# A change to a kernel

A Trainium2 kernel in Tile. Each change is traced through the code before it is run; then its result is given, and at the end why.

## The inputs

From the reference program:

~~~python
D_MODEL = 1024
BATCH = 1
SEQ = 1024
DEPTH = 2
CHUNK = 64
SB_HEADS = 8
SB_HEAD_DIM = D_MODEL // 16
SB_WIDTH = SB_HEADS * SB_HEAD_DIM
SB_BLOCK = 128
HG_HEAD_DIM = D_MODEL // 8
HG_HEADS = 4
HG_WIDTH = HG_HEADS * HG_HEAD_DIM
HG_CHUNK = CHUNK // 4
MIX_WIDTH = SB_WIDTH + HG_WIDTH
IN_WIDTH = 3 * SB_WIDTH + 4 * HG_WIDTH
SPLIT_POINTS = (SB_WIDTH, 2 * SB_WIDTH, 3 * SB_WIDTH,
                3 * SB_WIDTH + HG_WIDTH, 3 * SB_WIDTH + 2 * HG_WIDTH,
                3 * SB_WIDTH + 3 * HG_WIDTH)
CONV_WIDTH = 31
D_FF = 4 * D_MODEL
N_AB = (DEPTH + 1) // 2
N_CONV = DEPTH // 2
RMS_EPS = 1e-6
LN_EPS = 1e-5
kernel_name = "hybrid_stickbreak_hgrn2_conformer_trunk"
_first_inputs = setup_inputs
_narrow_inputs = setup_inputs
~~~

The reference program's inputs, by name, type and shape:

~~~text
x: float32 [1, 1024, 1024]
norm_mix_g: float32 [2, 1024]
norm_ffn_g: float32 [2, 1024]
w_in_ab: float32 [1, 1024, 3584]
w_out_ab: float32 [1, 1024, 1024]
hg_lb_logits: float32 [3, 512]
hg_norm_g: float32 [1, 4, 128]
conv_w_glu: float32 [1, 1024, 2048]
conv_b_glu: float32 [1, 2048]
conv_w_dw: float32 [1, 31, 1024]
conv_b_dw: float32 [1, 1024]
conv_ln_g: float32 [1, 1024]
conv_ln_b: float32 [1, 1024]
conv_w_pw: float32 [1, 1024, 1024]
conv_b_pw: float32 [1, 1024]
w_ff1: float32 [2, 1024, 4096]
w_ff2: float32 [2, 4096, 1024]
final_norm_g: float32 [1024]
~~~

## The kernel

This version passes the check below. Parts that the changes do not touch are left out, as marked.

~~~python
from contextlib import ExitStack
import concourse.bass as bass
import concourse.tile as tile
from concourse import mybir
from concourse.masks import make_identity
from concourse._compat import with_exitstack
F32 = mybir.dt.float32
F32R = mybir.dt.float32r
BF16 = mybir.dt.bfloat16
AF = mybir.ActivationFunctionType
ALU = mybir.AluOpType
PSUM = bass.MemoryType.PSUM
P = 128
D = 1024
T = 1024
H = 512
KT = D // P
# ... lines 18 to 24 stand in the diff
V_BGLU, V_DW, V_BDW, V_LNG, V_LNB, V_BPW, V_FIN = 48, 64, 312, 320, 328, 336, 344
NV = 352
@with_exitstack
def kernel_body(
    ctx: ExitStack,
    tc: tile.TileContext,
    xT: bass.AP,
    vecs: bass.AP,
    w_in: bass.AP,
    w_out: bass.AP,
    w_glu: bass.AP,
    w_pw: bass.AP,
    w_ff1: bass.AP,
    w_ff2: bass.AP,
    out: bass.AP,
):
    nc = tc.nc
    PE, ACT, DVE, POOL = nc.tensor, nc.scalar, nc.vector, nc.gpsimd
    const = ctx.enter_context(tc.tile_pool(name="const", bufs=1))
    wp = ctx.enter_context(tc.tile_pool(name="wp", bufs=3))
    up = ctx.enter_context(tc.tile_pool(name="up", bufs=16))
    hx = ctx.enter_context(tc.tile_pool(name="hx", bufs=2 * KT))
    tp = ctx.enter_context(tc.tile_pool(name="tp", bufs=2))
    pm = ctx.enter_context(tc.tile_pool(name="pm", bufs=2, space=PSUM))
    vec = const.tile([P, NV], F32, name="vec")
    nc.scalar.dma_start(vec, vecs)
    ident = const.tile([P, P], F32, name="ident")
    make_identity(nc, ident)
    ones = const.tile([P, P], F32, name="ones")
    DVE.memset(ones, 1.0)
    nhalf = const.tile([P, 4], F32, name="nhalf")
    POOL.memset(nhalf, -0.5)
    o_dram = [tc.dram_tile([P, T], F32, name=f"o_dram{i}") for i in range(KT)]
    def panel(src, n):
        raw = wp.tile([P, KT * P], F32, tag="wraw", name="wraw", bufs=2)
        nc.sync.dma_start(raw[:, :n], src)
        hl = wp.tile([P, 2, KT * P], F32R, tag="whl", name="whl")
        with tc.high_priority(offset=PRIO):
            ACT.activation(hl[:, 0, :n], raw[:, :n], AF.Copy)
            DVE.tensor_tensor(hl[:, 1, :n], raw[:, :n], hl[:, 0, :n].bitcast(F32), ALU.subtract)
        return hl
    def gemm(ps, hl, mov, koff=0, start=True, stop=True):
        n = len(mov)
        for k in range(n):
            c = slice((k + koff) * P, (k + koff + 1) * P)
            hi, lo = mov[k]
            PE.matmul(ps, hl[:, 0, c], hi, start=start and k == 0, stop=False)
            PE.matmul(ps, hl[:, 0, c], lo, start=False, stop=False)
            PE.matmul(ps, hl[:, 1, c], hi, start=False, stop=stop and k == n - 1)
    def stats(pool, tag, src, count, eps, dst):
        ps = pool.tile([P, H], F32, tag=tag, name="st")
        for c in range(4):
            PE.matmul(ps[:, 2 * c:2 * c + 2], src[:, c * P:(c + 1) * P], ones[:, 0:2],
                      start=True, stop=True, skip_group_check=True)
        m = tp.tile([P, 4], F32, tag="st_m", name="st_m")
        DVE.tensor_scalar(m, ps[:, 0:8:2], 1.0 / count, eps, ALU.mult, ALU.add)
        r = tp.tile([P, 4], F32, tag="st_r", name="st_r")
        POOL.tensor_tensor(r, m, nhalf, ALU.pow)
        t = tp.tile([P, 4], F32, tag="st_t", name="st_t")
        DVE.tensor_tensor(t, r, r, ALU.mult)
        DVE.tensor_tensor(t, t, m, ALU.mult)
        DVE.tensor_scalar(t, t, -0.5, 1.5, ALU.mult, ALU.add)
        DVE.tensor_tensor(r, r, t, ALU.mult)
        pb = pool.tile([P, H], F32, tag=tag, name="stb")
        for c in range(4):
            dg = tp.tile([P, P], F32, tag="st_dg", name="st_dg")
            DVE.tensor_scalar(dg, ident, r[:, c:c + 1], None, ALU.mult)
            PE.matmul(pb[:, c * P:(c + 1) * P], ones, dg, start=True, stop=True, skip_group_check=True)
        ACT.activation(dst, pb, AF.Copy)
    def colsum_sq(src, each=None):
        acc = tp.tile([P, H], F32, tag="acc", name="acc", bufs=1)
        for k in range(KT):
            x = src(k)
            if each is not None:
                each(k, x)
            if k == 0:
                ACT.activation(acc, x, AF.Square)
            else:
                sq = tp.tile([P, H], F32, tag="sq", name="sq")
                ACT.activation(sq, x, AF.Square)
                DVE.tensor_tensor(acc, acc, sq, ALU.add)
        return acc
    def split(t, x):
        ACT.activation(t[:, 0], x, AF.Copy)
        DVE.tensor_tensor(t[:, 1], x, t[:, 0].bitcast(F32), ALU.subtract)
    def utile(name):
        return up.tile([P, 2, H], F32R, tag="u", name=name)
    def parts(ts):
        return [(t[:, 0], t[:, 1]) for t in ts]
    def htile(name):
        return hx.tile([P, H], F32, tag="hx", name=name)
    def scaled(src, gcol, r):
        us = []
        for k in range(KT):
            t = tp.tile([P, H], F32, tag="sq", name="un")
            DVE.scalar_tensor_tensor(t, src(k), vec[:, gcol + k:gcol + k + 1], r, ALU.mult, ALU.mult)
            us.append(utile("u"))
            split(us[k], t)
        return parts(us)
# ... lines 124 to 137 stand in the diff
    mx = wk.tile([P, 4], F32, name="lbmx")
    ex = wk.tile([P, 3, 4], F32, name="lbex")
    DVE.tensor_tensor(mx, lg[:, 0], lg[:, 1], ALU.max)
    DVE.tensor_tensor(mx, mx, lg[:, 2], ALU.max)
    for r in range(3):
        DVE.tensor_tensor(ex[:, r], lg[:, r], mx, ALU.subtract)
    ACT.activation(ex, ex, AF.Exp)
    DVE.tensor_tensor(mx, ex[:, 0], ex[:, 1], ALU.add)
    DVE.tensor_tensor(mx, mx, ex[:, 2], ALU.add)
    DVE.reciprocal(mx, mx)
    DVE.tensor_tensor(lb, ex[:, 0], mx, ALU.mult)
    DVE.tensor_scalar(lbc, lb, -1.0, 1.0, ALU.mult, ALU.add)
    identb = wk.tile([P, P], BF16, name="identb")
    DVE.tensor_copy(identb, ident)
    negm = wk.tile([P, P], BF16, name="negm")
    POOL.memset(negm, 0.0)
    POOL.affine_select(negm, negm, pattern=[[-1, P]], compare_op=ALU.is_gt, fill=-1e30,
                       base=0, channel_multiplier=1)
    cmask = wk.tile([P, P], F32, name="cmask")
    POOL.memset(cmask, 1.0)
    POOL.affine_select(cmask, cmask, pattern=[[1, P]], compare_op=ALU.is_ge, fill=0.0,
                       base=0, channel_multiplier=-1)
    cm = cmask.rearrange("p (b s) -> p b s", s=32)
# ... lines 161 to 323 stand in the diff
                ACT.activation(sT[b:b + s, :, b + s:b + 2 * s], z[b:b + s, :, b + s:b + 2 * s], AF.Copy)
# ... lines 325 to 364 stand in the diff
    def o_out(k, hf):
        def put(t):
            nc.scalar.dma_start(o_dram[k][:, hf * H:(hf + 1) * H], t)
        return put
    def load_o(hf, ks):
        us = {}
        for k in ks:
            raw = wp.tile([P, KT * P], F32, tag="wraw", name="oraw", bufs=2)
            nc.scalar.dma_start(raw[:, :H], o_dram[k][:, hf * H:(hf + 1) * H])
            us[k] = utile("ou")
            split(us[k], raw[:, :H])
        return us
    def project(w, u, hf, bias=None):
        for n in range(KT):
            hl = panel(w[n], D)
            ps = pm.tile([P, H], F32, tag="mm", name="mm")
            gemm(ps, hl, u)
            d = hs(hf)(n)
            with tc.high_priority(offset=PRIO):
                if bias is None:
                    DVE.tensor_tensor(d, d, ps, ALU.add)
                else:
                    DVE.scalar_tensor_tensor(d, ps, vec[:, bias + n:bias + n + 1], d, ALU.add, ALU.add)
    def load_x(hf):
# ... lines 389 to 431 stand in the diff
    cv = ctx.enter_context(tc.tile_pool(name="cv", bufs=1))
    pm2 = ctx.enter_context(tc.tile_pool(name="pm2", bufs=1, space=PSUM))
    def mm():
        return pm2.tile([P, H], F32, tag="mm2", name="mm2", bufs=4)
    def rt():
        return tq.tile([P, H], F32, tag="rbc", name="rbc", bufs=2)
    def norm(hf, gcol):
        r = rt()
        stats(pm2, "st", colsum_sq(hs(hf)), D, 1e-6, r)
        return scaled(hs(hf), gcol, r)
    def mlp_norm(layer, hf):
        return norm(hf, V_FFN + 8 * layer)
    def mlp(layer, hf, u):
        for f0 in range(0, FT, GF):
            hid = []
            for f in range(f0, f0 + GF):
                hl = panel(w_ff1[layer, f], D)
                ps = mm()
                gemm(ps, hl, u)
                with tc.high_priority(offset=PRIO):
                    t = tq.tile([P, H], F32, tag="relu", name="relu")
                    ACT.activation(t, ps, AF.Relu)
                    hh = hid_p.tile([P, 2, H], F32R, tag="hid", name="hid")
                    ACT.activation(hh[:, 0], t, AF.Square)
                    s = tq.tile([P, H], F32, tag="sqr", name="sqr")
                    ACT.activation(s, t, AF.Square)
                    DVE.tensor_tensor(hh[:, 1], s, hh[:, 0].bitcast(F32), ALU.subtract)
                hid.append(hh)
                yield
            for n in range(KT):
                hl = panel(w_ff2[layer, n, :, f0 * P:(f0 + GF) * P], GF * P)
                ps = mm()
                gemm(ps, hl, parts(hid))
                d = hs(hf)(n)
                with tc.high_priority(offset=PRIO):
                    DVE.tensor_tensor(d, d, ps, ALU.add)
                yield
    halo = cv.tile([P, KT, HALO], F32, name="halo")
    def glu(hf, u, c):
        hl = panel(w_glu[KT + c], D)
        pg = pm.tile([P, H], F32, tag="mm", name="pg")
        gemm(pg, hl, u)
        hl = panel(w_glu[c], D)
        pa = pm.tile([P, H], F32, tag="mm", name="pa")
        gemm(pa, hl, u)
        a = cv.tile([P, HALO + H], F32, tag="ay", name="a", bufs=9)
        tg = tq.tile([P, H], F32, tag="tg", name="tg", bufs=1)
        with tc.high_priority(offset=PRIO):
            ACT.activation(tg, pg, AF.Sigmoid, bias=vec[:, V_BGLU + KT + c:V_BGLU + KT + c + 1])
            DVE.scalar_tensor_tensor(a[:, HALO:], pa, vec[:, V_BGLU + c:V_BGLU + c + 1], tg, ALU.add, ALU.mult)
            if hf == 0:
                POOL.memset(a[:, :HALO], 0.0)
                POOL.tensor_copy(halo[:, c], a[:, H:H + HALO])
            else:
                POOL.tensor_copy(a[:, :HALO], halo[:, c])
        return a
    def conv(a, c):
        y = cv.tile([P, HALO + H], F32, tag="ay", name="y", bufs=9)
        y = y[:, :H]
        w = lambda j: vec[:, V_DW + c * NTAP + j:V_DW + c * NTAP + j + 1]
        DVE.tensor_scalar(y, a[:, 0:H], w(0), vec[:, V_BDW + c:V_BDW + c + 1], ALU.mult, ALU.add)
        for j in range(1, NTAP):
            DVE.scalar_tensor_tensor(y, a[:, j:j + H], w(j), y, ALU.mult, ALU.add)
        return y
    def ln_silu(ys):
        acc = tp.tile([P, H], F32, tag="acc", name="lacc", bufs=1)
        DVE.tensor_tensor(acc, ys[0], ys[1], ALU.add)
        for c in range(2, KT):
            DVE.tensor_tensor(acc, acc, ys[c], ALU.add)
        ps = pm2.tile([P, H], F32, tag="st", name="mean")
        PE.matmul(ps, ones, acc, start=True, stop=True)
        mu = tp.tile([P, H], F32, tag="sq", name="mu")
        ACT.activation(mu, ps, AF.Copy, scale=1.0 / D)
        for c in range(KT):
            DVE.tensor_tensor(ys[c], ys[c], mu, ALU.subtract)
        r = rt()
        stats(pm2, "st", colsum_sq(lambda c: ys[c]), D, 1e-5, r)
        res = []
        for c in range(KT):
            DVE.tensor_tensor(ys[c], ys[c], r, ALU.mult)
            DVE.tensor_scalar(ys[c], ys[c], vec[:, V_LNG + c:V_LNG + c + 1],
                              vec[:, V_LNB + c:V_LNB + c + 1], ALU.mult, ALU.add)
            sg = tp.tile([P, H], F32, tag="sq", name="sg")
            ACT.activation(sg, ys[c], AF.Sigmoid)
            DVE.tensor_tensor(sg, ys[c], sg, ALU.mult)
            res.append(utile("cu"))
            split(res[c], sg)
        return parts(res)
    def pw(cu, hf):
        project(w_pw, cu, hf, V_BPW)
    def final(hf):
        r = rt()
        src = hs(hf)
        stats(pm2, "st", colsum_sq(src), D, 1e-6, r)
        for k in range(KT):
            o = tq.tile([P, H], F32, tag="sqr", name="fo")
            DVE.scalar_tensor_tensor(o, src(k), vec[:, V_FIN + k:V_FIN + k + 1], r, ALU.mult, ALU.mult)
            nc.scalar.dma_start(out[:, k, hf * H:(hf + 1) * H], o)
    def steps(gen, n=None):
        for _ in range(n if n is not None else 1000):
            if next(gen, gen) is gen:
                break
    def glu_conv(hf, u, gen, skip):
        ys = []
        for c in range(KT):
            a = glu(hf, u, c)
            ys.append(conv(a, c))
            if c >= skip:
                steps(gen, 4)
        steps(gen, 4 * skip)
        return ys
    ua = mlp_norm(0, 0)
    project(w_out, ou[1], 1)
    m = mlp(0, 0, ua)
    steps(m, 16)
    ub = mlp_norm(0, 1)
    steps(m)
    ug = norm(0, V_MIX + 8)
    m = mlp(0, 1, ub)
    steps(m, 8)
    ys = glu_conv(0, ug, m, 0)
    cu = ln_silu(ys)
    steps(m)
    ug = norm(1, V_MIX + 8)
# ... lines 556 to 560 left out
    steps(m, 24)
    pw(cu, 1)
    ub = mlp_norm(1, 1)
    steps(m)
    final(0)
    m = mlp(1, 1, ub)
    steps(m)
# ... lines 568 to 572 left out
def _cols(v):
    import numpy as np
    return np.ascontiguousarray(v.reshape(-1, P).T)
def layout(inputs):
# ... lines 577 to 579 left out
    for hd in range(8):
        qk = [np.arange(64) + 64 * hd, np.arange(64) + 512 + 64 * hd]
        cols += qk if hd % 2 == 0 else qk[::-1]
    cols = np.concatenate(cols + [np.arange(512) + c for c in (1024, 2048, 1536, 2560, 3072)])
    dw = a["conv_w_dw"][0].T.reshape(KT, P, NTAP).transpose(1, 0, 2).reshape(P, KT * NTAP)
# ... lines 585 to 588 left out
    return {
        "xT": np.ascontiguousarray(a["x"][0].T.reshape(KT, P, T).transpose(1, 0, 2)),
        "vecs": np.ascontiguousarray(vecs),
        "w_in": _panels(a["w_in_ab"][0][:, cols]),
        "w_out": _panels(a["w_out_ab"][0]),
# ... lines 594 to 598 left out
def kernel(**inputs):
# ... lines 600 to 606 left out
    args = [nc.dram_tensor(k, v.shape, _mybir.dt.from_np(v.dtype), kind="ExternalInput").ap()
            for k, v in arrays.items()]
    args.append(nc.dram_tensor("outT", (P, KT, T), F32, kind="ExternalOutput").ap())
# ... lines 610 to 613 left out
    return np.ascontiguousarray(got.transpose(2, 1, 0).reshape(1, T, D))
~~~

## The check

Each version is built for the chip and then run in the instruction-level simulator with its race detector on. The run must end, and the outputs must be finite and agree with the reference within bounds. A version can fail by a data race, a semaphore race, a deadlock, NaN or inf, wrong values, a read of memory that it has not written, or a refusal by the build. The simulator fills memory that was never written with NaN and refuses most reads of bytes that still belong to an earlier tile. Tile gives a tile its slot at its first write; tiles of one tag take their slots in the order in which the code first writes them, while other ready work may be reordered; a deadlock over slots is found when the kernel is built.

## Change 1, to the kernel above

~~~diff
--- before.py
+++ after.py
@@ -18,7 +18,6 @@
 FT = 32
 NTAP = 31
 HALO = NTAP - 1
-WT = 1
 GF = 8
 PRIO = 400
 V_MIX, V_FFN, V_LB, V_HGN = 0, 16, 32, 44
@@ -124,14 +123,23 @@
     s1 = ctx.enter_context(ExitStack())
     wk = s1.enter_context(tc.tile_pool(name="wk", bufs=1))
     pz = s1.enter_context(tc.tile_pool(name="pz", bufs=2, space=PSUM))
-    u0 = []
+    xs = [[htile("xk") for _ in range(KT)] for _ in range(2)]
     for hf in range(2):
-        xs = [htile("xk") for _ in range(KT)]
         for k in range(KT):
-            (nc.scalar if k % 2 else nc.sync).dma_start(xs[k], xT[:, k, hf * H:(hf + 1) * H])
-        rm = wk.tile([P, H], F32, tag="ot", name="rm", bufs=2)
-        stats(pz, "tr", colsum_sq(lambda k: xs[k]), D, 1e-6, rm)
-        u0.append(scaled(lambda k: xs[k], V_MIX, rm))
+            nc.sync.dma_start(xs[hf][k], xT[:, k, hf * H:(hf + 1) * H])
+    us = []
+    for k in range(KT):
+        us.append(utile("u"))
+        g = vec[:, V_MIX + k:V_MIX + k + 1]
+        with tc.high_priority(offset=PRIO):
+            ACT.activation(us[k][:, 0], xs[0][k], AF.Copy, scale=g)
+            DVE.scalar_tensor_tensor(us[k][:, 1], xs[0][k], g, us[k][:, 0].bitcast(F32), ALU.mult, ALU.subtract)
+    u0 = [parts(us), None]
+    rm0 = wk.tile([P, H], F32, name="rm0")
+    stats(pz, "tr", colsum_sq(lambda k: xs[0][k]), D, 1e-6, rm0)
+    rm1 = wk.tile([P, H], F32, tag="ot", name="rm1", bufs=2)
+    stats(pz, "tr", colsum_sq(lambda k: xs[1][k]), D, 1e-6, rm1)
+    u0[1] = scaled(lambda k: xs[1][k], V_MIX, rm1)
     lg = vec[:, V_LB:V_LB + 12].rearrange("p (r h) -> p r h", r=3)
     lb = const.tile([P, 4], F32, name="lb")
     lbc = const.tile([P, 4], F32, name="lbc")
@@ -161,163 +169,182 @@
     POOL.affine_select(cm, cm, pattern=[[-32, 4], [0, 32]], compare_op=ALU.is_ge,
                        fill=0.0, base=0, channel_multiplier=1)
     N_QK, N_V, N_F, N_Q, N_I, N_G = 0, 8, 12, 16, 20, 24
+    wl = {}
+    def w_panel(n):
+        if n not in wl:
+            wl[n] = panel(w_in[n], D)
+        return wl[n]
+    def proj(n, hf, copy=False):
+        ps = pm.tile([P, H], F32, tag="mm", name="mm")
+        gemm(ps, w_panel(n), u0[hf])
+        if hf and not copy:
+            return ps
+        raw = wk.tile([P, H], F32, tag="raw", name="raw", bufs=2)
+        with tc.high_priority(offset=PRIO):
+            if hf:
+                ACT.activation(raw, ps, AF.Copy)
+            else:
+                DVE.tensor_tensor(raw, ps, rm0, ALU.mult)
+        return raw
     kl = wk.tile([P, T], F32R, name="kl")
-    vh = {}
-    def v_proj(pr):
-        hl = panel(w_in[N_V + pr], D)
-        for h in range(2):
-            vh[2 * pr + h] = wk.tile([P, KT, P], F32R, tag="vh", name="vh", bufs=3)
-        for hf in range(2):
-            ps = pm.tile([P, H], F32, tag="mm", name="mm")
-            gemm(ps, hl, u0[hf])
-            raw = wk.tile([P, H], F32, tag="raw", name="raw", bufs=2)
-            with tc.high_priority(offset=PRIO):
-                ACT.activation(raw, ps, AF.Copy)
-            pt = pz.tile([P, 4, P], F32, tag="tr", name="vtr")
-            for c in range(4):
-                PE.transpose(pt[:, c], raw[:, c * P:(c + 1) * P], ident)
-            for h in range(2):
-                dst = vh[2 * pr + h][:, 4 * hf:4 * hf + 4]
-                hi, lo = dst[:, :, 64 * h:64 * h + 64], dst[:, :, 64 - 64 * h:128 - 64 * h]
-                src = pt[:, :, 64 * h:64 * h + 64]
-                ACT.activation(hi, src, AF.Copy)
-                DVE.tensor_tensor(lo, src, hi.bitcast(F32), ALU.subtract)
-    def qk_proj(hd):
-        qs = wk.tile([P, T], F32R, tag="qs", name="qs", bufs=2)
-        kd = wk.tile([P, T], F32R, tag="kd", name="kd", bufs=2)
+    qs, kd, vn, vh = {}, {}, {}, {}
+    def v_proj(pr, hf):
+        if hf == 0:
+            vn[pr] = wk.tile([P, KT, P], F32, tag="vn", name="vn")
+        raw = proj(N_V + pr, hf, copy=True)
+        pt = pz.tile([P, 4, P], F32, tag="tr", name="vtr")
+        for c in range(4):
+            PE.transpose(pt[:, c], raw[:, c * P:(c + 1) * P], ident)
+        ACT.activation(vn[pr][:, 4 * hf:4 * hf + 4], pt, AF.Copy)
+    def qk_proj(hd, hf):
+        if hf == 0:
+            kd[hd] = wk.tile([P, T], F32R, tag="kd", name="kd", bufs=2)
+        qs[hd, hf] = wk.tile([P, H], F32R, tag="qs", name="qs", bufs=3)
         a, b = (slice(0, 64), slice(64, 128)) if hd % 2 == 0 else (slice(64, 128), slice(0, 64))
-        hl = panel(w_in[N_QK + hd], D)
-        for hf in range(2):
-            tk = slice(hf * H, (hf + 1) * H)
-            ps = pm.tile([P, H], F32, tag="mm", name="mm")
-            gemm(ps, hl, u0[hf])
-            with tc.high_priority(offset=PRIO):
-                ACT.activation(kd[b, tk], ps[b], AF.Copy)
-                ACT.activation(qs[a, tk], ps[a], AF.Copy)
-                DVE.tensor_tensor(kl[a, tk], ps[b], kd[b, tk].bitcast(F32), ALU.subtract)
-                DVE.tensor_tensor(qs[b, tk], ps[a], qs[a, tk].bitcast(F32), ALU.subtract)
-            nc.gpsimd.dma_start(kd[a, tk], kd[b, tk])
-        return qs, kd
-    def attn(hd, hf, qs, kd):
+        tk = slice(hf * H, (hf + 1) * H)
+        ps = proj(N_QK + hd, hf)
+        with tc.high_priority(offset=PRIO):
+            ACT.activation(kd[hd][b, tk], ps[b], AF.Copy)
+            ACT.activation(qs[hd, hf][a], ps[a], AF.Copy)
+            DVE.tensor_tensor(kl[a, tk], ps[b], kd[hd][b, tk].bitcast(F32), ALU.subtract)
+            DVE.tensor_tensor(qs[hd, hf][b], ps[a], qs[hd, hf][a].bitcast(F32), ALU.subtract)
+        nc.gpsimd.dma_start(kd[hd][a, tk], kd[hd][b, tk])
+    def v_split(hd):
+        h = hd % 2
+        vh[hd] = wk.tile([P, KT, P], F32R, tag="vh", name="vh", bufs=2)
+        hi, lo = vh[hd][:, :, 64 * h:64 * h + 64], vh[hd][:, :, 64 - 64 * h:128 - 64 * h]
+        src = vn[hd // 2][:, :, 64 * h:64 * h + 64]
+        ACT.activation(hi, src, AF.Copy)
+        DVE.tensor_tensor(lo, src, hi.bitcast(F32), ALU.subtract)
+    def attn(hd, hf):
         rows = slice(0, 64) if hd % 2 == 0 else slice(64, 128)
         other = slice(64, 128) if hd % 2 == 0 else slice(0, 64)
-        ot = wk.tile([P, H], F32, tag="ot", name="ot", bufs=2)
-        av = pz.tile([P, H], F32, tag="av", name="av")
+        live = {}
+        def weights(i):
+            nk = (i + 1) * P
+            be = wk.tile([P, T], F32, tag="be", name="be", bufs=3)
+            ke = wk.tile([P, T], F32, tag="ke", name="ke", bufs=2)
+            q = slice((i % 4) * P, (i % 4 + 1) * P)
+            for c0 in range(0, nk, H):
+                w = min(H, nk - c0)
+                z = pz.tile([P, H], F32, tag="z", name="z")
+                PE.matmul(z[:, :w], qs[hd, hf][:, q], kd[hd][:, c0:c0 + w], start=True, stop=False)
+                if c0 + w == nk:
+                    PE.matmul(z[:, w - P:w], identb, negm, start=False, stop=False, skip_group_check=True)
+                PE.matmul(z[:, :w], qs[hd, hf][rows, q], kl[rows, c0:c0 + w], start=False, stop=True)
+                ACT.activation(ke[:, c0:c0 + w], z[:, :w], AF.Sigmoid, scale=-0.125)
+                ACT.activation(be[:, c0:c0 + w], z[:, :w], AF.Sigmoid, scale=0.125)
+            kr = ke[:, 0:nk][:, ::-1]
+            DVE.tensor_tensor_scan(kr, kr, kr, 1.0, ALU.mult, ALU.min)
+            DVE.tensor_tensor(be[:, 0:nk - 1], be[:, 0:nk - 1], ke[:, 1:nk], ALU.mult)
+            live[i] = be
+        def apply(g, nb, b0):
+            qo = g * 256
+            i0 = 4 * hf + 2 * g
+            pt = pz.tile([P, 2, 256], F32, tag="tr", name="wtr")
+            last = b0 == nb - 2
+            for b in range(2):
+                for i in range(2):
+                    if last and b == 1 and i == 0:
+                        continue
+                    PE.transpose(pt[:, b, i * P:(i + 1) * P],
+                                 live[i0 + i][:, (b0 + b) * P:(b0 + b + 1) * P], ident)
+            wt = wk.tile([P, 2, 2, 256], F32R, tag="wt", name="wt", bufs=2)
+            for bs, cs in ([(slice(0, 2), slice(0, 256))] if not last else
+                           [(slice(0, 1), slice(0, 256)), (slice(1, 2), slice(P, 256))]):
+                ACT.activation(wt[:, 0, bs, cs], pt[:, bs, cs], AF.Copy)
+                DVE.tensor_tensor(wt[:, 1, bs, cs], pt[:, bs, cs],
+                                  wt[:, 0, bs, cs].bitcast(F32), ALU.subtract)
+            def mul(b, part, start, stop):
+                o = P if last and b == 1 else 0
+                PE.matmul(live["av"][:, qo + o:qo + 256], vh[hd][:, b0 + b, :], wt[:, part, b, o:],
+                          start=start, stop=stop, skip_group_check=not (start or stop))
+            mul(0, 0, last, False)
+            mul(1, 0, False, False)
+            mul(1, 1, False, False)
+            mul(0, 1, False, b0 == 0)
+        def begin():
+            if hf == 0:
+                v_split(hd)
+            live["av"] = pz.tile([P, H], F32, tag="av", name="av")
+        def end():
+            ot = wk.tile([P, H], F32, tag="ot", name="ot", bufs=2)
+            ACT.activation(ot[rows], live["av"][other], AF.Copy)
+            DVE.tensor_tensor(ot[rows], live["av"][rows], ot[rows], ALU.add)
+            nc.scalar.dma_start(o_dram[hd // 2][rows, hf * H:(hf + 1) * H], ot[rows])
+        steps = [begin]
         for g in range(2):
-            ws = []
-            for i in (4 * hf + 2 * g, 4 * hf + 2 * g + 1):
-                nk = (i + 1) * P
-                be = wk.tile([P, T], F32, tag="be", name="be", bufs=3)
-                ke = wk.tile([P, T], F32, tag="ke", name="ke", bufs=2)
-                q = slice(i * P, (i + 1) * P)
-                for c0 in range(0, nk, H):
-                    w = min(H, nk - c0)
-                    z = pz.tile([P, H], F32, tag="z", name="z")
-                    PE.matmul(z[:, :w], qs[:, q], kd[:, c0:c0 + w], start=True, stop=False)
-                    if c0 + w == nk:
-                        PE.matmul(z[:, w - P:w], identb, negm, start=False, stop=False,
-                                  skip_group_check=True)
-                    PE.matmul(z[:, :w], qs[rows, q], kl[rows, c0:c0 + w], start=False, stop=True)
-                    ACT.activation(ke[:, c0:c0 + w], z[:, :w], AF.Sigmoid, scale=-0.125)
-                    ACT.activation(be[:, c0:c0 + w], z[:, :w], AF.Sigmoid, scale=0.125)
-                kr = ke[:, 0:nk][:, ::-1]
-                DVE.tensor_tensor_scan(kr, kr, kr, 1.0, ALU.mult, ALU.min)
-                DVE.tensor_tensor(be[:, 0:nk - 1], be[:, 0:nk - 1], ke[:, 1:nk], ALU.mult)
-                ws.append(be)
-            nb = 4 * hf + 2 * g + 2
-            qo = g * 256
-            for b0 in range(nb - 2, -1, -2):
-                pt = pz.tile([P, 2, 256], F32, tag="tr", name="wtr")
-                last = b0 == nb - 2
-                for b in range(2):
-                    for i in range(2):
-                        if last and b == 1 and i == 0:
-                            continue
-                        PE.transpose(pt[:, b, i * P:(i + 1) * P],
-                                     ws[i][:, (b0 + b) * P:(b0 + b + 1) * P], ident)
-                wt = wk.tile([P, 2, 2, 256], F32R, tag="wt", name="wt", bufs=WT)
-                for bs, cs in ([(slice(0, 2), slice(0, 256))] if not last else
-                               [(slice(0, 1), slice(0, 256)), (slice(1, 2), slice(P, 256))]):
-                    ACT.activation(wt[:, 0, bs, cs], pt[:, bs, cs], AF.Copy)
-                    DVE.tensor_tensor(wt[:, 1, bs, cs], pt[:, bs, cs],
-                                      wt[:, 0, bs, cs].bitcast(F32), ALU.subtract)
-                def mul(b, part, start, stop):
-                    o = P if last and b == 1 else 0
-                    PE.matmul(av[:, qo + o:qo + 256], vh[hd][:, b0 + b, :], wt[:, part, b, o:],
-                              start=start, stop=stop, skip_group_check=not (start or stop))
-                mul(0, 0, last, False)
-                mul(1, 0, False, False)
-                mul(1, 1, False, False)
-                mul(0, 1, False, b0 == 0)
-        ACT.activation(ot[rows], av[other], AF.Copy)
-        DVE.tensor_tensor(ot[rows], av[rows], ot[rows], ALU.add)
-        nc.scalar.dma_start(o_dram[hd // 2][rows, hf * H:(hf + 1) * H], ot[rows])
+            i0 = 4 * hf + 2 * g
+            steps += [lambda i=i0: weights(i), lambda i=i0 + 1: weights(i)]
+            steps += [lambda g=g, nb=i0 + 2, b0=b0: apply(g, nb, b0) for b0 in range(i0, -1, -2)]
+        return steps + [end]
     two = lambda t: t.rearrange("p (b two) -> p b two", two=2)
     bc = lambda t, n, s: t.unsqueeze(2).broadcast_to([P, n, s])
-    states = {}
-    def hg_proj(hd, hf, what, hl, t):
-        ps = pm.tile([P, H], F32, tag="mm", name="mm")
-        gemm(ps, hl, u0[hf])
+    hin, carry = {}, {}
+    def hg_proj(hd, what, hf):
+        n = {"f": N_F, "q": N_Q, "i": N_I, "g": N_G}[what] + hd
+        src = proj(n, hf, copy=what == "i")
+        t = None if what == "i" else htile("h" + what)
         with tc.high_priority(offset=PRIO):
             if what == "f":
-                t["f"] = ff = htile("hf")
-                t["k"] = kk = htile("hk")
-                ACT.activation(ff, ps, AF.Sigmoid)
-                DVE.tensor_scalar(ff, ff, lbc[:, hd:hd + 1], lb[:, hd:hd + 1], ALU.mult, ALU.add)
-                DVE.tensor_scalar(kk, ff, -1.0, 1.0, ALU.mult, ALU.add)
+                ACT.activation(t, src, AF.Sigmoid)
+                DVE.tensor_scalar(t, t, lbc[:, hd:hd + 1], lb[:, hd:hd + 1], ALU.mult, ALU.add)
             elif what == "q":
-                t["q"] = htile("hq")
-                ACT.activation(t["q"], ps, AF.Copy)
-            elif what == "i":
-                raw = wk.tile([P, H], F32, tag="raw", name="raw", bufs=2)
-                ACT.activation(raw, ps, AF.Copy)
-            else:
-                t["g"] = htile("hg")
-                ACT.activation(t["g"], ps, AF.Sigmoid)
-                DVE.tensor_tensor(t["g"], t["g"], ps, ALU.mult)
+                ACT.activation(t, src, AF.Copy)
+            elif what == "g":
+                ACT.activation(t, src, AF.Sigmoid)
+                DVE.tensor_tensor(t, t, src, ALU.mult)
         if what == "i":
             pt = pz.tile([P, 4, P], F32, tag="tr", name="itr")
             for c in range(4):
-                PE.transpose(pt[:, c], raw[:, c * P:(c + 1) * P], ident)
-            t["i"] = htile("hi").rearrange("p (c v) -> p c v", c=4)
-            ACT.activation(t["i"], pt, AF.Copy)
-    def hg(hd, hf, t, dst):
-        ff, kk, qd, iv = t["f"], t["k"], t["q"], t["i"]
-        pp = htile("hp")
-        b16 = lambda t: t.rearrange("p (b s) -> p b s", s=16)
-        POOL.memset(pp, 0.0)
-        DVE.tensor_copy(b16(pp)[:, :, 0], b16(ff)[:, :, 0])
-        DVE.memset(b16(ff)[:, :, 0], 0.0)
-        DVE.tensor_tensor_scan(pp, ff, pp, 1.0, ALU.mult, ALU.add)
-        tot = wk.tile([P, 32], F32, tag="tot", name="tot")
-        DVE.tensor_copy(tot, b16(pp)[:, :, 15])
-        DVE.tensor_tensor(qd, qd, pp, ALU.mult)
-        DVE.reciprocal(ff, pp)
-        rtot = wk.tile([P, 16], F32, tag="rtot", name="rtot")
-        DVE.tensor_copy(rtot, b16(ff)[:, 0::2, 15])
-        DVE.tensor_tensor(ff, ff, kk, ALU.mult)
-        b32 = lambda t: t.rearrange("p (b two s) -> p b two s", two=2, s=16)
-        DVE.tensor_tensor(b32(qd)[:, :, 0], b32(qd)[:, :, 0], bc(rtot, 16, 16), ALU.mult)
-        DVE.tensor_tensor(b32(ff)[:, :, 0], b32(ff)[:, :, 0], bc(two(tot)[:, :, 0], 16, 16), ALU.mult)
-        tots = [tot]
-        for lv in range(3):
-            n = 16 >> lv
-            x = wk.tile([P, n], F32, tag=f"tot{n}", name="tots")
-            DVE.tensor_tensor(x, two(tots[-1])[:, :, 0], two(tots[-1])[:, :, 1], ALU.mult)
-            tots.append(x)
-        sT = tp.tile([P, H], F32, tag="acc", name="sT", bufs=1).rearrange("p (c q) -> p c q", c=4)
+                PE.transpose(pt[:, c], src[:, c * P:(c + 1) * P], ident)
+            t = htile("hi").rearrange("p (c v) -> p c v", c=4)
+            ACT.activation(t, pt, AF.Copy)
+        hin[hd, what, hf] = t
+    def hg(hd, hf, dst):
+        L = {}
+        def gates():
+            ff, qd = hin[hd, "f", hf], hin[hd, "q", hf]
+            kk, pp = htile("hk"), htile("hp")
+            DVE.tensor_scalar(kk, ff, -1.0, 1.0, ALU.mult, ALU.add)
+            b16 = lambda t: t.rearrange("p (b s) -> p b s", s=16)
+            POOL.memset(pp, 0.0)
+            DVE.tensor_copy(b16(pp)[:, :, 0], b16(ff)[:, :, 0])
+            DVE.memset(b16(ff)[:, :, 0], 0.0)
+            DVE.tensor_tensor_scan(pp, ff, pp, 1.0, ALU.mult, ALU.add)
+            tot = wk.tile([P, 32], F32, tag="tot", name="tot")
+            DVE.tensor_copy(tot, b16(pp)[:, :, 15])
+            DVE.tensor_tensor(qd, qd, pp, ALU.mult)
+            DVE.reciprocal(ff, pp)
+            L["rtot"] = wk.tile([P, 16], F32, tag="rtot", name="rtot")
+            DVE.tensor_copy(L["rtot"], b16(ff)[:, 0::2, 15])
+            DVE.tensor_tensor(ff, ff, kk, ALU.mult)
+            L["tots"] = [tot]
+            for lv in range(3):
+                n = 16 >> lv
+                x = wk.tile([P, n], F32, tag=f"tot{n}", name="tots")
+                DVE.tensor_tensor(x, two(L["tots"][-1])[:, :, 0], two(L["tots"][-1])[:, :, 1], ALU.mult)
+                L["tots"].append(x)
         def scores():
+            ff, qd = hin[hd, "f", hf], hin[hd, "q", hf]
             z = pz.tile([P, 4, P], F32, tag="z", name="zs")
             for c in range(4):
                 cc = slice(c * P, (c + 1) * P)
                 PE.matmul(z[:, c], ff[:, cc], qd[:, cc], start=True, stop=True, skip_group_check=True)
             return z
-        z = scores()
-        DVE.tensor_tensor(sT, z, cmask.unsqueeze(1).broadcast_to([P, 4, P]), ALU.mult)
-        w32 = lambda t: t.rearrange("p (b s) -> p b s", s=32)
-        DVE.tensor_tensor(w32(qd), w32(qd), bc(two(tot)[:, :, 0], 16, 32), ALU.mult)
-        DVE.tensor_tensor(w32(ff), w32(ff), bc(two(tot)[:, :, 1], 16, 32), ALU.mult)
-        for lv in (1, 2):
+        def level0():
+            ff, qd, tot = hin[hd, "f", hf], hin[hd, "q", hf], L["tots"][0]
+            b32 = lambda t: t.rearrange("p (b two s) -> p b two s", two=2, s=16)
+            DVE.tensor_tensor(b32(qd)[:, :, 0], b32(qd)[:, :, 0], bc(L["rtot"], 16, 16), ALU.mult)
+            DVE.tensor_tensor(b32(ff)[:, :, 0], b32(ff)[:, :, 0], bc(two(tot)[:, :, 0], 16, 16), ALU.mult)
+            L["sT"] = tp.tile([P, H], F32, tag="acc", name="sT", bufs=1).rearrange("p (c q) -> p c q", c=4)
+            z = scores()
+            DVE.tensor_tensor(L["sT"], z, cmask.unsqueeze(1).broadcast_to([P, 4, P]), ALU.mult)
+            w32 = lambda t: t.rearrange("p (b s) -> p b s", s=32)
+            DVE.tensor_tensor(w32(qd), w32(qd), bc(two(tot)[:, :, 0], 16, 32), ALU.mult)
+            DVE.tensor_tensor(w32(ff), w32(ff), bc(two(tot)[:, :, 1], 16, 32), ALU.mult)
+        def level(lv):
+            ff, qd, sT = hin[hd, "f", hf], hin[hd, "q", hf], L["sT"]
             s = 16 << lv
             z = scores()
             for b in range(0, P, 2 * s):
@@ -325,40 +352,56 @@
             nb = H // (2 * s)
             qv = qd.rearrange("p (b two s) -> p b two s", two=2, s=s)
             kv = ff.rearrange("p (b two s) -> p b two s", two=2, s=s)
-            tv = two(tots[lv])
+            tv = two(L["tots"][lv])
             DVE.tensor_tensor(qv[:, :, 1], qv[:, :, 1], bc(tv[:, :, 0], nb, s), ALU.mult)
             DVE.tensor_tensor(kv[:, :, 0], kv[:, :, 0], bc(tv[:, :, 1], nb, s), ALU.mult)
-        pt = pz.tile([P, 4, P], F32, tag="tr", name="ktr")
-        for c in range(4):
-            PE.transpose(pt[:, c], ff[:, c * P:(c + 1) * P], ident)
-        kn = wk.tile([P, H], F32, tag="raw", name="kn", bufs=2).rearrange("p (c d) -> p c d", c=4)
-        ACT.activation(kn, pt, AF.Copy)
-        n = 4 if hf == 0 else 3
-        kv = pz.tile([P, 4, P], F32, tag="tr", name="kv")
-        for c in range(n):
-            PE.matmul(kv[:, c], kn[:, c], iv[:, c], start=True, stop=True, skip_group_check=True)
-        before = [states[hd]] if hf else [None]
-        st = wk.tile([P, 4, P], F32, tag="state", name="state", bufs=2)
-        for c in range(n):
-            if before[-1] is None:
-                DVE.tensor_copy(st[:, c], kv[:, c])
-            else:
-                DVE.scalar_tensor_tensor(st[:, c], before[-1], tots[3][:, c:c + 1], kv[:, c], ALU.mult, ALU.add)
-            before.append(st[:, c])
-        states[hd] = st[:, 3]
-        av = pz.tile([P, 4, P], F32, tag="av", name="ho")
-        for c in range(4):
-            PE.matmul(av[:, c], iv[:, c], sT[:, c], start=True, stop=before[c] is None)
-            if before[c] is not None:
-                PE.matmul(av[:, c], before[c], qd[:, c * P:(c + 1) * P], start=False, stop=True)
-        avf = av.rearrange("p c q -> p (c q)")
-        sq = tp.tile([P, H], F32, tag="sq", name="hsq")
-        ACT.activation(sq, avf, AF.Square)
-        rh = wk.tile([P, H], F32, tag="ot", name="hrh", bufs=2)
-        stats(pz, "tr", sq, P, 1e-6, rh)
-        DVE.scalar_tensor_tensor(rh, avf, vec[:, V_HGN + hd:V_HGN + hd + 1], rh, ALU.mult, ALU.mult)
-        DVE.tensor_tensor(rh, rh, t["g"], ALU.mult)
-        dst(rh)
+        def state():
+            ff, iv = hin[hd, "f", hf], hin[hd, "i", hf]
+            pt = pz.tile([P, 4, P], F32, tag="tr", name="ktr")
+            for c in range(4):
+                PE.transpose(pt[:, c], ff[:, c * P:(c + 1) * P], ident)
+            kn = wk.tile([P, H], F32, tag="raw", name="kn", bufs=2).rearrange("p (c d) -> p c d", c=4)
+            ACT.activation(kn, pt, AF.Copy)
+            n = 4 if hf == 0 else 3
+            kv = pz.tile([P, 4, P], F32, tag="tr", name="kv")
+            for c in range(n):
+                PE.matmul(kv[:, c], kn[:, c], iv[:, c], start=True, stop=True, skip_group_check=True)
+            before = [carry.get(hd)]
+            st = tp.tile([P, H], F32, tag="sq", name="state").rearrange("p (c v) -> p c v", c=4)
+            for c in range(n):
+                if c == 3:
+                    carry[hd] = new = wk.tile([P, P], F32, tag="carry", name="carry")
+                else:
+                    new = st[:, c]
+                if before[-1] is None:
+                    DVE.tensor_copy(new, kv[:, c])
+                else:
+                    DVE.scalar_tensor_tensor(new, before[-1], L["tots"][3][:, c:c + 1], kv[:, c],
+                                             ALU.mult, ALU.add)
+                before.append(new)
+            L["before"] = before
+        def output():
+            qd, iv, before = hin[hd, "q", hf], hin[hd, "i", hf], L["before"]
+            av = pz.tile([P, 4, P], F32, tag="av", name="ho")
+            for c in range(4):
+                PE.matmul(av[:, c], iv[:, c], L["sT"][:, c], start=True, stop=before[c] is None)
+                if before[c] is not None:
+                    PE.matmul(av[:, c], before[c], qd[:, c * P:(c + 1) * P], start=False, stop=True)
+            L["av"] = av.rearrange("p c q -> p (c q)")
+            sq = tp.tile([P, H], F32, tag="sq", name="hsq")
+            ACT.activation(sq, L["av"], AF.Square)
+            L["rh"] = wk.tile([P, H], F32, tag="ot", name="hrh", bufs=2)
+            stats(pz, "tr", sq, P, 1e-6, L["rh"])
+        def finish():
+            rh = L["rh"]
+            DVE.scalar_tensor_tensor(rh, L["av"], vec[:, V_HGN + hd:V_HGN + hd + 1], rh, ALU.mult, ALU.mult)
+            DVE.tensor_tensor(rh, rh, hin[hd, "g", hf], ALU.mult)
+            dst(rh)
+        return [gates, level0, lambda: level(1), lambda: level(2), state, output, finish]
+    def merge(*lists):
+        todo = sorted(((i + 0.5) / len(x), j, i) for j, x in enumerate(lists) for i in range(len(x)))
+        for _, j, i in todo:
+            lists[j][i]()
     ht = [[None] * KT, [None] * KT]
     def hs(hf):
         return lambda k: ht[hf][k]
@@ -389,43 +432,36 @@
         for n in range(KT):
             ht[hf][n] = htile("ht")
             nc.scalar.dma_start(ht[hf][n], xT[:, n, hf * H:(hf + 1) * H])
-    NS = {"f": N_F, "q": N_Q, "i": N_I, "g": N_G}
-    qkt = {}
-    def head(hd):
-        qkt[hd] = qk_proj(hd)
-    def attend(hd):
-        attn(hd, 0, *qkt[hd])
-        attn(hd, 1, *qkt[hd])
-    for pr in range(3):
-        v_proj(pr)
-        head(2 * pr)
-        attend(2 * pr)
-        hl, t = {}, ({}, {})
-        for what, hf in (("f", 0), ("q", 0), ("i", 0), ("f", 1), ("q", 1), ("i", 1), ("g", 0), ("g", 1)):
-            if hf == 0:
-                hl[what] = panel(w_in[NS[what] + pr], D)
-            hg_proj(pr, hf, what, hl[what], t[hf])
-        head(2 * pr + 1)
-        hg(pr, 0, t[0], o_out(4 + pr, 0))
-        hg(pr, 1, t[1], o_out(4 + pr, 1))
-        attend(2 * pr + 1)
-    v_proj(3)
-    head(6)
-    attend(6)
-    head(7)
-    attend(7)
-    t = ({}, {})
+    def halves(f, *a):
+        return [lambda hf=hf: f(*a, hf) for hf in range(2)]
+    def h_steps(hd, what):
+        return sum((halves(hg_proj, hd, w) for w in what), [])
+    def first(fs):
+        return [f[0] for f in fs] + [f[1] for f in fs]
+    for f in first([halves(v_proj, 0), halves(qk_proj, 0), halves(hg_proj, 0, "f")]):
+        f()
+    for f in h_steps(0, "qig"):
+        f()
     ou = [None, None]
+    for j in range(7):
+        u, odd = divmod(j, 2)
+        panels = halves(qk_proj, j + 1)
+        if u < 3:
+            panels += halves(v_proj, u + 1) + h_steps(u + 1, "q") if odd else h_steps(u + 1, "f")
+            if odd:
+                panels += h_steps(u + 1, "ig")
+        merge(attn(j, 0) + attn(j, 1), hg(u, odd, o_out(4 + u, odd)), panels)
+    merge(attn(7, 0))
     for hf in range(2):
-        for what in "fqig":
-            hg_proj(3, hf, what, panel(w_in[NS[what] + 3], D), t[hf])
-    for hf in range(2):
-        ou[hf] = load_o(hf, (0, 1, 2, 4, 5, 6, 3))
-        ou[hf][7] = utile("ou")
-        hg(3, hf, t[hf], lambda x: split(ou[hf][7], x))
-        ou[hf] = parts([ou[hf][k] for k in range(KT)])
+        us = load_o(hf, (0, 1, 2, 4, 5, 6, 7) if hf == 0 else (0, 1, 2, 4, 5, 6))
         load_x(hf)
-    project(w_out, ou[0], 0)
+        if hf:
+            us[7] = utile("ou")
+            merge(hg(3, 1, lambda x: split(us[7], x)), attn(7, 1))
+        us.update(load_o(hf, (3,)))
+        ou[hf] = parts([us[k] for k in range(KT)])
+        if hf == 0:
+            project(w_out, ou[0], 0)
     s1.close()
     tq = ctx.enter_context(tc.tile_pool(name="tq", bufs=2))
     hid_p = ctx.enter_context(tc.tile_pool(name="hid", bufs=9))
~~~

### Trace

1. The hunks in diff order.
   - Constants: `WT` is removed.
   - Input norm: `xs` becomes 16 `htile`s (tag `hx`). `us` is built from unnormalised half 0, and `rm0` and `rm1` are new in `wk`.
   - Projections: `w_panel` caches panels (tag `whl`, 3 slots). `proj` is new. `vn` (1 slot) is new, `qs` becomes [P, H] with 3 slots, and `vh` goes from 3 slots to 2.
   - Attention: `attn` returns a list of steps. `wt` has 2 slots, and `av` is held in `live`.
   - HGRN: `hg_proj` fills `hin`. `hg` returns seven steps, `kk` moves into `gates`, and `state` becomes `st` (tag `sq`) plus `carry` (1 slot). `merge` interleaves the lists.
   - Driver: a loop of 7 merges, then a tail that issues `load_o`, `load_x`, the last merge and `project`.

2. `WT` was used only in `bufs=WT`; the new line has `bufs=2`. No printed line still names it, so this closes.

3. Is half 0 still normalised? `us[k]` holds x times g without the row norm. `proj` for hf 0 always executes `DVE.tensor_tensor(raw, ps, rm0, ALU.mult)`, with `copy` or without it. For hf 1 the operand comes from `scaled(..., rm1)`, so the PSUM tile is already normalised. The norm depends on the token, which is the free column of `ps`, and `rm0` is [P, H] over the tokens of half 0. The algebra holds.

4. Operand legality in `qk_proj`. `kl[a, tk]` is computed from `ps[b]` and `kd[hd][b, tk]`. For hf 0 both inputs are SBUF tensors starting at the same partition, so the Trainium skill's hazard of two SBUF inputs in different quadrants does not arise. The `qs` line reads `ps[a]` and `qs[a]`, again a matched start. For hf 1 only one input is in PSUM. In `finish`, `L["av"]` is the one PSUM input and `rh` is SBUF. In `end`, `live["av"][rows]` is PSUM with `ot[rows]` in SBUF. These are legal.

5. PSUM banks: `pm` has 2 for `mm`; `pz` has `z`, `tr` and `av` at 2 each, for 8 in all. `av` is held by `attn` from its first matmul to `end`, and by `hg` from `output` to `finish`. `attn(j, 0)` ends before `attn(j, 1)` begins in list order, so at most two are wanted at a time. In `state`, `pt` is consumed into `kn` before `kv` is used, so `tr` turns over.

6. The `whl` slots. The opening runs `v_proj(0,0)`, `qk_proj(0,0)`, `hg_proj(0,"f",0)`, which leaves three cached panels live, then the three hf 1 calls that release them. Three slots are enough. Later, `halves` places both uses of a panel next to each other in its list.

7. `vn` has 1 slot. Can `v_proj(u + 1, 0)` need it before `v_split(2u + 1)` has read it? In an odd j, `begin` is entry 0 of the longest list, so its sort key is the smallest and `v_split` is issued first. The wait is on earlier work. `vh` with 2 slots holds the present head and the next one.

8. `qs` has 3 slots. `qs[j,0]`, `qs[j,1]` and `qs[j+1,0]` fill them; `qs[j+1,1]` waits for the four `weights` of `attn(j, 0)`. Those need `be`, `ke` and `z`, none of which comes after `qs[j+1,1]` in the `qs` order, so the wait can be met. `kl` rows alternate with the parity of the head, so head j+1 writes the other 64 rows.

9. `carry` and `st`. `hg(hd, 0)` writes `carry[hd]` at c = 3; `hg(hd, 1)` has n = 3 and only reads it. The next write is `hg(hd + 1, 0)`, in a later merge. `st` (tag `sq`, 2 slots) lives from `state` to `output`, where `hsq` takes the second slot. Both fit. `sT` is the only `acc` user in that span.

10. The `hx` slots, 16 in number (`bufs=2 * KT`).
    - Start: the 16 `xs` fill the pool. The first `htile("hf")` waits for an `xs[0]` tile, whose readers (the split and `colsum_sq`) need no later `hx` tile. Closed.
    - j = 0: head 0 holds 4 kinds × 2 halves = 8, `hk` and `hp` add 2, and `f` of head 1 adds 2, giving 12.
    - j = 1: head 0 half 1 holds 4, `f` of head 1 holds 2, `hk` and `hp` add 2, and q, i, g of head 1 add 6, giving 14.
    - j = 4 and 5 are the same with head 3 as the incoming one, so `hin[3, *, 0]` and `hin[3, *, 1]` are all written by the end of j = 5.
    - j = 6: `hg(3, 0)` uses half 0, whose 4 tiles are then free. The 4 tiles of half 1 remain.

11. The tail, on the same tag. With hf = 0, `load_x(0)` writes 8 tiles by `ht[hf][n] = htile("ht")` and the DMA below it: 4 + 8 = 12 live. `project(w_out, ou[0], 0)` updates these eight in place, and `hs(0)` is read until `final(0)`, so none is released here.
    With hf = 1, `load_x(hf)` stands before `merge(hg(3, 1, ...), attn(7, 1))`. It asks for 8 more: 12 + 8 = 20 against 16. The first four DMAs, n = 0 to 3, take the free slots; n = 4 must wait for a release.

12. Who can release one? The eight `ht[0]` tiles are needed until much later. The others are `hin[3, "f", 1]`, `"q"`, `"i"` and `"g"`, whose last readers are in `hg(3, 1)`. Its first step does `kk, pp = htile("hk"), htile("hp")` and writes them by `DVE.tensor_scalar(kk, ff, ...)` and `POOL.memset(pp, 0.0)`. These are `hx` tiles first written after the eight `ht[1]` tiles in code order, so they queue behind n = 4 to 7.
    Could any of the four be freed without `kk` or `pp`? `ff` is rewritten by `DVE.tensor_tensor_scan(pp, ff, pp, ...)` and later by `DVE.tensor_tensor(ff, ff, kk, ...)`; `qd` is multiplied by `pp`; `iv` meets `kn`, a transpose of the final `ff`, and is read again in `output`; `"g"` is read in `finish`, after `output`. All four depend on `gates`.
    So n = 4 waits for `hg(3, 1)`, and `hg(3, 1)` waits for slots behind n = 4. Reordering of other ready work does not help, since the order within a tag is fixed. The removed tail ran `hg(3, hf, ...)` before `load_x(hf)`, which put the release first.

13. Other places. keep `load_o(0, ...)` with row 7 follows `hg(3, 0)` through `o_out(7, 0)`, and row 3 is loaded after `attn(7, hf)` has stored it. SBUF change in `wk` per partition: `vn` +4 KiB, `wt` +4, `rm0` +2, `vh` −4, `qs` −2, `state`/`carry` −3.5, about +0.5 KiB, too small to add up further.

14. Forecast: the cycle over `hx` in the tail is certain on every schedule, because 20 tiles are wanted from 16 slots and the only releases lie behind the queue. It is met when the kernel is built, before any value could be compared. No other fault was found.

Verdict before the run: it deadlocks (chance of passing: 4 in 100).

### Result

The version deadlocked.

~~~text
DeadlockException: Deadlock detected!
Tile ht_5052 (needed by I-5053, InstDMACopy from kernel.py::434) is waiting for a slot of tag 'hx' of pool 'hx' (bufs=16); all of that tag's slots are held by hf_3493, hg_4202, hi_4048, hq_3893, ht_4745, ht_4747, ht_4749, ht_4751, ht_4753, ht_4755, ht_4757, ht_4759, ht_5044, ht_5046, ht_5048, ht_5050.
If the tiles on a line above must be live at the same time, raise bufs= for their tag or give some of them another tag.
  line 646, in kernel: with _tile.TileContext(nc) as tc:
~~~

## Trying a fix

Steps 11 and 12 found this fault: `ht_5052` is tile n = 4 of `load_x(1)`, and the message's 16 holders are the four `hin[3, *, 1]` tiles, eight `ht[0]` tiles and `ht[1]` tiles 0 to 3. The loads must follow `hg(3, 1)`.

~~~diff
--- before.py
+++ after.py
@@ -455,8 +455,8 @@
     for hf in range(2):
         us = load_o(hf, (0, 1, 2, 4, 5, 6, 7) if hf == 0 else (0, 1, 2, 4, 5, 6))
-        load_x(hf)
         if hf:
             us[7] = utile("ou")
             merge(hg(3, 1, lambda x: split(us[7], x)), attn(7, 1))
+        load_x(hf)
         us.update(load_o(hf, (3,)))
         ou[hf] = parts([us[k] for k in range(KT)])
~~~

During the last merge `hx` holds 8 `ht[0]`, 4 `hin` and `hk` plus `hp`, 14 of 16. The six temporary tiles then release without any later `hx` tile, and `ht[1]` brings the total to exactly 16. `u` also reaches 16 with both `ou` halves, after `u0` is finished. No space is added. A second fault hidden by the failed build, in values or races, is the remaining risk. Chance of passing: 87 in 100.

The patched version passed the check.

The pass confirms that moving `load_x(hf)` removes the cycle over `hx`, and no second fault showed; the patched version was not run on a chip. The patch cures the fault. "The loads must follow `hg(3, 1)`" is too strong: it is enough that `hk` and `hp` are first written before them, so the loads could also stand after `gates`. Given up is the early place of the half 1 loads in the code.

## Why change 1 failed

The rule comes from the check's text: tiles of one tag are first written in code order. A batch that overfills a tag is a deadlock where the work that frees its slots must first write a tile of that tag behind it. Before the change, each half's `hg` call stood ahead of its `load_x`, so its temporary tiles never queued behind that half's own residual tiles.

On a chip. The build stops while the instructions are being ordered, so no program exists and nothing reaches a chip.

The trace in hindsight. Steps 10 to 12 decided it, and their counts hold: 4 tiles of head 3 remain after j = 6, 12 are live after `load_x(0)`, and 20 are wanted from 16 slots.

The passing run agrees with the slot orders of steps 5 to 9. Step 13's space sum counts the change alone; the passing build settles that the total fits.

To carry over. When a change moves a batch of tile writes ahead of the work that frees slots of the same tag, count the live tiles at that point and check whether the freeing work must itself first write a tile of that tag.
